# A change to a kernel

A Trainium2 kernel in raw Bass. Each change is traced through the code before it is run; then its result is given, and at the end why.

## The inputs

From the reference program:

~~~python
D_MODEL = 1024
BATCH = 1
SEQ = 512
DEPTH = 1
GRID_W = 64
CTX_LEN = 256
FF_HALF = 2816
F_GROUPS = 4
F_GROUP_DIM = 128
F_WIDTH = F_GROUPS * F_GROUP_DIM
M_HEADS = 4
M_HEAD_DIM = 256
M_WIDTH = M_HEADS * M_HEAD_DIM
CONV_K = 3
CHUNK = 128
N_ADA = 9
EPS = 1e-6
COL_F = 0
COL_Q = COL_F + F_WIDTH
COL_K = COL_Q + M_WIDTH
COL_V = COL_K + M_WIDTH
COL_O = COL_V + M_WIDTH
COL_GATES = COL_O + M_WIDTH
COL_BR = COL_GATES + 4 * M_HEADS
IN_WIDTH = COL_BR + 2 * D_MODEL
DN_HEADS = 8
DN_HEAD_DIM = 128
DN_DIM = DN_HEADS * DN_HEAD_DIM
DN_CHUNK = 64
CONV_WIDTH = 4
SGU_GROUPS = 8
SGU_GROUP_DIM = 128
SGU_DIM = SGU_GROUPS * SGU_GROUP_DIM
SGU_CHUNK = 128
N_GROUPS = 4
EXPERTS_PER_GROUP = 4
N_EXPERTS = N_GROUPS * EXPERTS_PER_GROUP
TOP_K_IN_GROUP = 2
EXPERT_FF = 256
DEEPNORM_ALPHA = (2.0 * DEPTH) ** 0.25
DEEPNORM_BETA = (8.0 * DEPTH) ** -0.25
LN_EPS = 1e-5
NORM_EPS = 1e-6
PROJ_SIZES = (3 * DN_DIM, DN_DIM, DN_HEADS, DN_HEADS, 2 * SGU_DIM, D_MODEL, D_MODEL)
def setup_inputs(seed=0):
    out = dict(first_inputs(seed))
    for name, value in second_inputs(seed + 1).items():
        if name != "x":
            out[name + "_2"] = value
    return out
def setup_inputs(seed=0):
    import zlib
    import numpy as np
    out = dict(_drawn_inputs(seed))
    spreads = {}
    factors = {'conv_b': 36.957,
     'head_g': 2.782,
     'sgu_ln_g_2': 5.486,
     'sgu_ln_b_2': 30.532,
     'router_group_b_2': 6.702,
     'router_expert_b_2': 29.398,
     'ln2_b_2': 2.851,
     'dn_norm_g_2': 2.803,
     'spatial_b_2': 2.76}
    for name, (base, spread) in spreads.items():
        noise = np.random.default_rng([zlib.crc32(name.encode()), seed]).standard_normal(out[name].shape)
        drawn = base * np.exp(spread * noise) if base else spread * noise
        out[name] = __import__('jax').numpy.asarray(drawn.astype(out[name].dtype))
    for name, factor in factors.items():
        out[name] = (out[name] * factor).astype(out[name].dtype)
    return out
~~~

## The kernel

This version passes the check below. Parts that the changes do not touch are left out, as marked.

~~~python
import contextlib
import numpy as np
import concourse.bass as bass
from concourse import mybir
F32 = mybir.dt.float32
F32R = mybir.dt.float32r
ALU = mybir.AluOpType
ACT = mybir.ActivationFunctionType
ds = bass.ds
P = 128
D = 1024
KT = D // P
T = 512
TC = 256
W = T + TC
# ... lines 16 to 18 left out
MH = 4
DH = 256
# ... lines 21 to 33 left out
ALPHA = 2.0 ** 0.25
# ... lines 35 to 40 left out
TMP = CONST + 4608
MAIN = TMP + 5 * W * 4 + 1024
# ... lines 43 to 59 left out
START = {}
_at = 0
for _n, _s, _f in STREAM:
    START[_n] = (_at, _at + _s)
# ... lines 64 to 102 left out
def slots(eng, a, b, body, straight=False):
# ... lines 104 to 154 left out
def pe_feature_major(e, p, kt, ntile, xh, xl, ctx, between=None, ready=None, half=None):
    done = None
# ... lines 157 to 164 left out
        done = three_pass(e, e.bank[2 * p + n][:, :], e.whi[p][:, at:at + P], e.wlo[p][:, at:at + P],
                          xh[:, k, 0:T], xl[:, k, 0:T], k == 0, k == kt - 1)
        if half is not None and (n, k) == (0, kt - 1):
            done.then_inc(half, 1)
    if ctx:
        for n in range(ntile):
            for k in range(kt):
                at = (n * kt + k) * P
                done = three_pass(e, e.bank[4 + p][:, n * TC:(n + 1) * TC], e.whi[p][:, at:at + P],
                                  e.wlo[p][:, at:at + P], xh[:, k, T:W], xl[:, k, T:W], k == 0, k == kt - 1)
    return done
def pe_token_major(e, p, ncol, xh, xl, ctx):
    done = None
    for t in range(NCH + (NCC if ctx else 0)):
        bank = e.bank[2 * p + t // 2] if t < NCH else e.bank[4 + p]
        out = bank[:, (t % 2) * ncol:(t % 2 + 1) * ncol]
        for k in range(KT):
# ... lines 182 to 185 left out
            done = e.nc.tensor.matmul(out, xl[:, k, tok], e.whi[p][:, col], start=False, stop=k == KT - 1)
# ... lines 187 to 189 left out
NSTRIP = 4
# ... lines 191 to 222 left out
        e, V = self.e, self.e.nc.vector
# ... lines 224 to 240 left out
    def out(self, r):
        return self.e.bank[6 + r // 2][:, (r % 2) * SLOT:(r % 2 + 1) * SLOT]
# ... lines 243 to 248 left out
    def pe(self, pe, i):
        if i > 1:
            pe.wait_ge(self.parted, PER_STEP * (i - 1))
            for r in range(PER_STEP):
                n = PER_STEP * (i - 2) + r
                last = self.turn(self.e.bank[7][:, SLOT + 4 * r:SLOT + 4 * r + 4], self.part[n % 4])
            last.then_inc(self.turned, 1)
        if i <= self.steps:
            for r in range(PER_STEP):
                pe.wait_ge(self.landed[r], 16 * i)
                if i > 1 and r == PER_STEP - 1:
                    pe.wait_ge(self.mixed, i - 1)
                self.product(self.out(r), self.ring[r]).then_inc(self.used, 1)
    def act(self, act, i):
        if i <= self.steps:
            for r in range(PER_STEP):
                n = PER_STEP * (i - 1) + r
                act.wait_ge(self.used, PER_STEP * i)
                if n >= 4:
                    act.wait_ge(self.turned, (n - 4) // PER_STEP + 1)
                self.e.nc.scalar.activation(self.part[n % 4][:, :], self.out(r), ACT.Copy).then_inc(self.parted, 1)
    def dve(self, dve, i):
        if i > 1:
            dve.wait_ge(self.turned, i - 1)
            self.shift(EARLY + PER_STEP * (i - 2), PER_STEP, self.e.bank[7][:, SLOT:SLOT + 4 * PER_STEP]
                       ).then_inc(self.mixed, 1)
        if i > self.steps:
            dve.wait_ge(self.mixed, self.steps)
            self.gains((1, 2), (0, 1, 2)).then_inc(self.chain, 1)
class FirstNorm:
    def __init__(self, e, uh, ul):
        self.e, self.uh, self.ul = e, uh, ul
# ... lines 281 to 288 left out
        self.acc, self.rstd = st.sb("acc", [P, W], TMP + 2 * W * 4), st.sb("rstd", [P, W], TMP + 4 * W * 4)
        self.t = [st.sb(f"t{r}", [P, W], TMP + r * W * 4) for r in range(4)]
        self.landed = [st.sem(f"landed{r}") for r in range(EARLY)]
        self.x_in = [st.sem(f"x_in{h}") for h in range(2)]
# ... lines 293 to 350 left out
    def act(self, act):
# ... lines 352 to 377 left out
        for k in range(KT):
# ... lines 379 to 385 left out
            for c, s in parts_of(W):
                last = nc.scalar.activation(self.t[k % 4][:, c], self.x[:, k, c], ACT.Identity,
                                            scale=e.gs[:, 0, k, s:s + 1], bias=e.mods[:, k, s:s + 1])
# ... lines 389 to 393 left out
    def dve(self, dve):
        nc, e = self.e.nc, self.e
        V = nc.vector
# ... lines 397 to 416 left out
        def scale(k):
# ... lines 418 to 448 left out
        self.acc = st.sb("run_acc", [P, w], TMP + 4 * W * 4)
        self.summed = st.sem("run_summed")
    def dve_start(self, dve):
        self.e.nc.vector.memset(self.acc[:, :], 0.0).then_inc(self.summed, 1)
    def act(self, act, y, i, p, g):
        if self.squares:
            act.wait_ge(self.e.acc_free, g + 1)
            self.e.nc.scalar.activation(self.sq[p][:, :], y, ACT.Square).then_inc(self.squared, 1)
    def dve(self, dve, y, i, p, g):
        if self.squares:
            dve.wait_ge(self.squared, i + 1)
        else:
            dve.wait_ge(self.e.acc_free, g + 1)
        dve.wait_ge(self.summed, i + 1)
        self.e.nc.vector.tensor_tensor(self.acc[:, :], self.acc[:, :], self.sq[p][:, :] if self.squares else y, ALU.add
                                       ).then_inc(self.summed, 1)
class NormFront:
    def __init__(self, e, name, w, y, uh, ul, seg, acc=None, post=None, pre=None, rstd=None, store=None):
        self.e, self.st, self.w, self.y, self.uh, self.ul = e, Stage(e, name), w, y, uh, ul
        self.acc, self.post, self.pre, self.store, self.rstd = acc, post, pre, store, rstd
        self.after = e.summed if e.block is not None else None
# ... lines 470 to 479 left out
        bank = self.e.bank[(4, 6)[n] + s]
# ... lines 481 to 493 left out
    def pe(self, pe):
        nc, e = self.e.nc, self.e
        if self.post is None:
            return
        if self.after is not None:
            pe.wait_ge(*self.after)
        for c, s in parts_of(self.w):
            last = nc.tensor.matmul(self.r(0, s), e.mean_ones[:, :], self.acc[:, c], start=True, stop=True)
        last.then_inc(self.mean_ready, 1)
        if self.pre is not None:
            pe.wait_ge(self.std_ready, 1)
            for k in range(KT):
                pe.wait_ge(self.squared, k + 1)
                for c, s in parts_of(self.w):
                    last = nc.tensor.matmul(self.r(1, s), e.mean_ones[:, :], self.sq[k % 2][:, c], start=k == 0,
                                            stop=k == KT - 1)
                last.then_inc(self.sq_summed, 1)
    def act(self, act):
# ... lines 512 to 516 left out
        if self.post is not None:
            act.wait_ge(self.mean_ready, 1)
            root(0)
            for k in range(KT):
                act.wait_ge(self.added, k + 1)
                if self.pre is None:
                    nc.scalar.activation(self.uh[:, k, :], self.t(k, 0), ACT.Copy)
                    nc.scalar.activation(self.y[:, k, :], self.t(k, 0), ACT.Copy).then_inc(self.kept, 1)
                else:
                    if k >= 2:
                        act.wait_ge(self.sq_summed, k - 1)
                    nc.scalar.activation(self.sq[k % 2][:, :], self.y[:, k, :], ACT.Square).then_inc(self.squared, 1)
# ... lines 529 to 538 left out
    def dve(self, dve):
        nc, e, y = self.e.nc, self.e, self.y
        def scale(k, gain, j, done, n):
# ... lines 542 to 544 left out
            last.then_inc(done, 1)
# ... lines 546 to 592 left out
SUMS = ("yy", "zz", "xz", "xx")
def strips(ap):
    return ap.rearrange("p (b c) -> p b c", c=NSTRIP * 64)
class NormSums:
    def __init__(self, e, name, w, y, x, j, temps_at, pick_at, banks, x_in):
        self.e, self.st, self.w, self.y, self.x, self.j, self.x_in = e, Stage(e, name), w, y, x, j, x_in
        self.acc = {q: self.st.sb(f"acc_{q}", [P, w], TMP + m * W * 4) for m, q in enumerate(SUMS)}
        self.tmp = {q: [self.st.sb(f"tmp_{q}{r}", [P, w], temps_at + (2 * m + r) * w * 4) for r in range(2)]
                    for m, q in enumerate(SUMS)}
        self.pick = self.st.sb("pick", [P, NSTRIP * P], pick_at)
        self.banks = dict(zip(SUMS, banks))
        self.pick_in, self.x_squared, self.y_squared, self.gated, self.z_squared, self.crossed, self.summed = (
            self.st.sem(n) for n in ("pick_in", "x_squared", "y_squared", "gated", "z_squared", "crossed", "summed"))
        self.sum_ready = {q: self.st.sem(f"sum_{q}") for q in SUMS}
    def sp(self, sp):
        sp.dma_start(self.pick[:, :], self.e.dram["pick"]).then_inc(self.pick_in, 16)
    def out(self, q, j):
        return self.e.bank[self.banks[q]][32 * j:32 * j + 32, 0:self.w // NSTRIP]
    def act(self, act, k, written):
        nc, r = self.e.nc, k % 2
        if k == 0:
            act.wait_ge(*self.x_in)
        if k >= 2:
            act.wait_ge(self.summed, max(1, k - 2))
        nc.scalar.activation(self.tmp["xx"][r][:, :], self.x[:, k, 0:self.w], ACT.Square).then_inc(self.x_squared, 1)
        if k == KT - 1:
            nc.scalar.activation(self.e.warm[:, :], self.e.eps[:, 0:1], ACT.Sqrt).then_inc(self.gated, 1)
        act.wait_ge(*written)
        nc.scalar.activation(self.tmp["yy"][r][:, :], self.y[:, k, 0:self.w], ACT.Square).then_inc(self.y_squared, 1)
        if k == KT - 1:
            for c, s in parts_of(self.w):
                last = nc.scalar.activation(self.tmp["zz"][r][:, c], self.y[:, k, c], ACT.Square,
                                            scale=self.e.gg[:, self.j, k, s:s + 1])
            last.then_inc(self.z_squared, 1)
            return
        act.wait_ge(self.y_squared, k + 1)
        self.gate(k).then_inc(self.gated, 1)
        act.wait_ge(self.gated, k + 1)
        nc.scalar.activation(self.tmp["zz"][r][:, :], self.y[:, k, 0:self.w], ACT.Square).then_inc(self.z_squared, 1)
    def gate(self, k):
        for c, s in parts_of(self.w):
            last = self.e.nc.scalar.activation(self.y[:, k, c], self.y[:, k, c], ACT.Copy,
                                               scale=self.e.gg[:, self.j, k, s:s + 1])
        return last
    def dve(self, dve, k, written):
        V, r = self.e.nc.vector, k % 2
        if k == 0:
            dve.wait_ge(*self.x_in)
        dve.wait_ge(*written)
        if k >= 2:
            dve.wait_ge(self.summed, max(1, k - 2))
        if k == KT - 1:
            for c, s in parts_of(self.w):
                last = V.scalar_tensor_tensor(self.tmp["xz"][r][:, c], self.y[:, k, c], self.e.gg[:, self.j, k, s:s + 1],
                                              self.x[:, k, c], ALU.mult, ALU.mult)
        else:
            dve.wait_ge(self.gated, k + 1)
            last = V.tensor_tensor(self.tmp["xz"][r][:, :], self.y[:, k, 0:self.w], self.x[:, k, 0:self.w], ALU.mult)
        last.then_inc(self.crossed, 1)
        if k == 0 or k == KT - 1:
            return
        dve.wait_ge(self.x_squared, k + 1)
        dve.wait_ge(self.z_squared, k + 1)
        dve.wait_ge(self.crossed, k + 1)
        if k >= 2:
            dve.wait_ge(self.summed, k - 1)
        for q in SUMS:
            before = self.tmp[q][0] if k == 1 else self.acc[q]
            last = V.tensor_tensor(self.acc[q][:, :], before[:, :], self.tmp[q][r][:, :], ALU.add)
        last.then_inc(self.summed, 1)
    def pe(self, pe):
        nc, e = self.e.nc, self.e
        ready = {"xx": self.x_squared, "yy": self.y_squared, "zz": self.z_squared, "xz": self.crossed}
        pe.wait_ge(self.summed, KT - 2)
        for q in ("xx", "yy", "zz", "xz"):
            for j in range(NSTRIP):
                nc.tensor.matmul(self.out(q, j), e.mean_ones[:, 0:32], strips(self.acc[q][:, :])[:, :, 64 * j:64 * j + 64],
                                 start=True, stop=False)
        for q in ("xx", "yy", "zz", "xz"):
            pe.wait_ge(ready[q], KT)
            for j in range(NSTRIP):
# ... lines 674 to 679 stand in the diff
        self.uh, self.ul, self.pre, self.g, self.store, self.joint = uh, ul, pre, g, store, joint
        self.r1, self.r2 = r1, r2
        w, sb, q = self.w, self.st.sb, self.w // NSTRIP
        self.R2, self.R1 = sb("r2s", [P, w], TMP), sb("r1s", [P, w], TMP + W * 4)
        self.sd1, self.inv1, self.a, self.b, self.c, self.d, self.sd2, self.inv2 = (
            sb(n, [P, q], TMP + 2 * W * 4 + m * W) for m, n in enumerate(
# ... lines 686 to 688 left out
        (self.chain, self.sd1_ready, self.inv1_ready, self.mean_ready, self.sd2_ready, self.inv2_ready, self.r1_psum,
         self.r2_psum, self.r1_ready, self.r2_ready, self.gated_last, self.z_ready, self.added, self.t_ready,
         self.u_ready, self.hi_ready, self.lo_ready, self.stored) = (self.st.sem(n) for n in (
             "chain", "sd1_ready", "inv1_ready", "mean_ready", "sd2_ready", "inv2_ready", "r1_psum", "r2_psum",
             "r1_ready", "r2_ready", "gated_last", "z_ready", "added", "t_ready", "u_ready", "hi_ready", "lo_ready",
# ... lines 694 to 699 left out
    def packed(self, bank, j):
        q = self.w // NSTRIP
        at = j * q if len(bank) == 1 else j % 2 * q
        return bank[j * len(bank) // NSTRIP][:, at:at + q]
    def spread(self, bank, src, done):
        for j in range(NSTRIP):
            last = self.e.nc.tensor.matmul(self.packed(bank, j), self.sums.pick[:, j * P:(j + 1) * P], src[:, :],
                                           start=True, stop=True)
        last.then_inc(done, 1)
# ... lines 709 to 715 stand in the diff
        self.spread(self.r2, self.inv2, self.r2_psum)
        pe.wait_ge(self.r1_ready, 1)
        pe.wait_ge(self.r2_ready, 1)
    def unpack(self, act, dst, bank, ready, done):
        q, n = self.w // NSTRIP, NSTRIP // len(bank)
        act.wait_ge(ready, 1)
        for m, b in enumerate(bank):
            out = dst[:, :].rearrange("p (b s c) -> p s b c", s=NSTRIP, c=64)[:, m * n:(m + 1) * n]
            src = b[:, 0:n * q].rearrange("p (s b c) -> p s b c", s=n, c=64)
            last = self.e.nc.scalar.activation(out, src, ACT.Copy)
        last.then_inc(done, 1)
    def act(self, act):
        nc, e, q = self.e.nc, self.e, self.w // NSTRIP
        p = (self.g + 1) % 2
        if self.joint:
            act.wait_ge(self.sums.sum_ready["yy"], 1)
        nc.scalar.activation(self.sd1[:, :], e.bank[self.sums.banks["yy"]][:, 0:q], ACT.Sqrt, bias=e.eps[:, 0:1]
                             ).then_inc(self.sd1_ready, 1)
        act.wait_ge(e.w_landed[p], 16 * ((self.g + 1) // 2) + 16)
        act.wait_ge(e.slot_done, self.g)
        act.wait_ge(e.w_split, self.g + 1)
        nc.scalar.activation(e.whi[p][:, :], e.raw[p][:, :], ACT.Copy).then_inc(e.w_hi, 1)
        act.wait_ge(self.mean_ready, 1)
        nc.scalar.activation(self.sd2[:, :], self.d[:, :], ACT.Sqrt, bias=e.eps[:, 0:1]).then_inc(self.sd2_ready, 1)
        self.unpack(act, self.R1, self.r1, self.r1_psum, self.r1_ready)
        if self.joint:
# ... lines 742 to 748 stand in the diff
            if k >= 2:
                act.wait_ge(self.lo_ready, k - 1)
            for c, s in parts_of(self.w):
                last = nc.scalar.activation(self.u[k % 2][:, c], self.t[k % 2][:, c], ACT.Identity,
                                            scale=e.gs[:, self.pre, k, s:s + 1],
# ... lines 754 to 756 left out
            nc.scalar.activation(self.uh[:, k, :], self.u[k % 2][:, :], ACT.Copy).then_inc(self.hi_ready, 1)
    def dve(self, dve):
        e, V, q, done = self.e, self.e.nc.vector, self.w // NSTRIP, [0]
        bank = {n: e.bank[b][:, 0:q] for n, b in self.sums.banks.items()}
        p = (self.g + 1) % 2
        def link(ins):
            done[0] += 1
            ins.then_inc(self.chain, 1)
            dve.wait_ge(self.chain, done[0])
# ... lines 766 to 768 left out
        if self.joint:
            for n in ("zz", "xz", "xx"):
                dve.wait_ge(self.sums.sum_ready[n], 1)
        link(V.tensor_tensor(self.a[:, :], bank["zz"], self.inv1[:, :], ALU.mult))
        link(V.scalar_tensor_tensor(self.b[:, :], bank["xz"], 2.0, self.a[:, :], ALU.mult, ALU.add))
        link(V.tensor_tensor(self.c[:, :], self.b[:, :], self.inv1[:, :], ALU.mult))
        V.tensor_tensor(self.d[:, :], bank["xx"], self.c[:, :], ALU.add).then_inc(self.mean_ready, 1)
        dve.wait_ge(self.sd2_ready, 1)
        V.reciprocal(self.inv2[:, :], self.sd2[:, :]).then_inc(self.inv2_ready, 1)
        dve.wait_ge(e.w_hi, self.g + 2)
        V.tensor_tensor(e.wlo[p][:, :], e.raw[p][:, :], e.whi[p][:, :].bitcast(F32), ALU.subtract).then_inc(e.w_split, 1)
# ... lines 780 to 787 stand in the diff
            V.tensor_tensor(self.ul[:, k, :], self.u[k % 2][:, :], self.uh[:, k, :].bitcast(F32), ALU.subtract
                            ).then_inc(self.lo_ready, 1)
        dve.wait_ge(self.r1_ready, 1)
        z(0)
        for k in range(KT):
            dve.wait_ge(self.z_ready, k + 1)
# ... lines 794 to 808 left out
def ffn(e, name, up, down, w, htiles, uh, ul, y, hid_at, front=None, late_load=None, cond=None, sums=None):
# ... lines 810 to 817 left out
    e.summed = (running.summed, KT + 1) if sums is None else None
    e.res_in = None
# ... lines 820 to 822 left out
    with block_of(e) as block:
        @block.sync
        def _(sp):
# ... lines 826 to 835 left out
            if late_load is not None:
# ... lines 837 to 839 left out
                sp.wait_ge(e.slot_done, START[f"{up}1"][1])
# ... lines 841 to 843 left out
            if late_load is not None:
                sp.wait_ge(late_load[2], 16)
                sp.wait_ge(sums.pick_in, 16)
# ... lines 847 to 851 left out
        def _(pe):
            if front is not None:
                front.pe(pe)
            for half in range(2):
                def up_slot(nm, i, p, g, ih, gh, ready=None):
                    pe_slot_begin(e, pe, g)
                    pe_feature_major(e, p, KT, 2, uh, ul, ctx, ready=ready).then_inc(e.slot_done, 1)
# ... lines 859 to 874 left out
                def down_slot(nm, i, p, g, ih, gh, ready=None):
                    pe_slot_begin(e, pe, g)
                    pe_feature_major(e, p, htiles, 1, hh, hl, ctx, ready=ready).then_inc(e.slot_done, 1)
# ... lines 878 to 883 left out
        def _(act):
            if front is not None:
                front.act(act)
            for half in range(2):
                def silu_slot(nm, i, p, g, ih, gh):
                    act.wait_ge(e.slot_done, g + 1)
# ... lines 890 to 896 left out
                    nc.scalar.activation(tile_at(hh, i), v[p][:, :], ACT.Copy).then_inc(hi_ready, 1)
# ... lines 898 to 911 left out
        def _(dve):
            if front is not None:
                front.dve(dve)
                dve.wait_ge(e.slot_done, a + 1)
            if running is not None:
                running.dve_start(dve)
            for half in range(2):
# ... lines 919 to 939 left out
                def out_slot(nm, i, p, g, ih, gh):
                    dve.wait_ge(e.slot_done, g + 1)
# ... lines 942 to 964 left out
class Product:
    def __init__(self, seg, pe_body, act_body=None, dve_body=None, ready=None, act_start=None, dve_start=None,
                 sp_start=None, sp_end=None, stages=(), straight=False, pe_end=None):
        self.straight, self.pe_end = straight, pe_end
        self.seg, self.pe_body, self.act_body, self.dve_body, self.ready = seg, pe_body, act_body, dve_body, ready
        self.act_start, self.dve_start, self.sp_start, self.sp_end, self.stages = (
            act_start, dve_start, sp_start, sp_end, stages)
# ... lines 972 to 982 left out
        def body(nm, i, p, g, ih, gh, ready=None):
# ... lines 984 to 1198 left out
        self.e, self.st, self.XF, self.yh, self.yl, self.uh, self.ul = e, Stage(e, "four"), XF, yh, yl, uh, ul
# ... lines 1200 to 1243 left out
    def act(self, act):
        nc, e = self.e.nc, self.e
        for n in range(8):
            act.wait_ge(self.ab_psum, n + 1)
            nc.scalar.activation(self.AB[:, n // 4, n % 4, :], e.bank[n % 2][:, 0:FH], ACT.Copy
                                 ).then_inc(self.ab_ready, 1)
        for gc in range(4):
            act.wait_ge(self.y_part, 3 * gc + 3)
            nc.scalar.activation(self.yh[:, gc, :], self.y[gc % 2][:, :], ACT.Copy).then_inc(self.hi_ready, 1)
    def dve(self, dve):
        nc, e = self.e.nc, self.e
        for gc in range(4):
            dve.wait_ge(self.y_psum, gc + 1)
            rows = self.y[gc % 2][:, :].rearrange("p (r q) -> p r q", q=GRID)
            half, mirror = e.bank[4 + gc % 2][:, 0:FH], e.bank[4 + gc % 2][:, FH:T]
            nc.vector.tensor_copy(rows[:, :, 0:FQ], half.rearrange("p (r q) -> p r q", q=FQ)).then_inc(self.y_part, 1)
            nc.vector.tensor_copy(rows[:, 0, FQ:GRID], mirror[:, FQ - 3::-1]).then_inc(self.y_part, 1)
            nc.vector.tensor_copy(rows[:, 1:T // GRID, FQ:GRID],
                                  mirror[:, T - FH - 1:FQ - 3:-1].rearrange("p (r q) -> p r q", q=FQ - 2)
                                  ).then_inc(self.y_part, 1)
            dve.wait_ge(self.y_part, 3 * gc + 3)
            dve.wait_ge(self.hi_ready, gc + 1)
            nc.vector.tensor_tensor(self.yl[:, gc, :], self.y[gc % 2][:, :], self.yh[:, gc, :].bitcast(F32), ALU.subtract
                                    ).then_inc(self.lo_ready, 1)
# ... lines 1268 to 1329 left out
    def pe(self, pe):
        e, R, n = self.e, 36, NCH + NCC
        pe.wait_ge(self.rows_ready, 1)
        for m, (rows, bank, at) in enumerate(((self.LF, 6, 0), (self.B, 6, n * R), (self.GR, 7, 0))):
            for c in range(n):
                last = e.nc.tensor.matmul(e.bank[bank][:, at + c * R:at + (c + 1) * R], rows[0:R, c * P:(c + 1) * P],
                                          e.ident[0:R, 0:R], start=True, stop=True)
        last.then_inc(self.col_psum, 1)
# ... lines 1338 to 1345 left out
def scan(e, Q, K, V, C, S, HT, RM, LF, GC, AE, DEC, SEL, MASK, tnum_at, four):
# ... lines 1347 to 1362 left out
    RD = [st.sb(f"rd{r}", [P, 2, MH], tnum_at + 2 * 4128 + r * 32) for r in range(2)]
# ... lines 1364 to 1378 left out
    with block_of(e) as block:
# ... lines 1380 to 1391 left out
        def _(pe):
# ... lines 1393 to 1414 left out
            def unit(g, h):
# ... lines 1416 to 1431 left out
                if upd[g]:
                    pe.wait_ge(kw_done, g + 1)
                    before = MH * count(upd, g) + h
# ... lines 1435 to 1463 left out
        def _(act):
            def keep(n):
# ... lines 1466 to 1468 left out
                nc.scalar.activation(out, e.bank[2 + n % 4][:, :].rearrange("p (m c) -> p m c", c=P), ACT.Copy,
                                     scale=DH ** -0.5).then_inc(kept, 1)
            def weigh(g):
# ... lines 1472 to 1478 left out
                if upd[g]:
# ... lines 1480 to 1483 left out
                    for h in range(MH):
                        last = nc.scalar.activation(KW[g % 2][:, h, :].rearrange("p (t c) -> p t c", c=P),
                                                    K[:, 2 * h:2 * h + 2, c:c + P], ACT.Copy,
                                                    scale=WM[:, h, end:end + 1])
# ... lines 1488 to 1499 left out
            def settle(g):
# ... lines 1501 to 1503 left out
                for h in range(MH):
                    last = nc.scalar.activation(HT[:, ch, h * DH:(h + 1) * DH], TN[r][:, h, 0:DH], ACT.Copy,
                                                scale=RD[r][:, 1, h:h + 1])
# ... lines 1507 to 1543 left out
        def _(dve):
            done = [0]
# ... lines 1546 to 1617 left out
class TurnGate:
    def __init__(self, e, name, x, heads, rstd, gain, gate, oh, ol, factor=None):
        self.e, self.st, self.heads, self.wide, self.factor = e, Stage(e, name), heads, D // heads, factor
        self.x, self.rstd, self.gain, self.gate, self.oh, self.ol = x, rstd, gain, gate, oh, ol
# ... lines 1622 to 1628 left out
    def dve_norm(self, dve):
        nc, done = self.e.nc, [0]
        def link(ins):
            done[0] += 1
            ins.then_inc(self.chain, 1)
            dve.wait_ge(self.chain, done[0])
# ... lines 1635 to 1665 left out
    def pe(self, pe, i):
        e = self.e
        pe.wait_ge(self.scaled, 1)
        if i:
            pe.wait_ge(self.v_ready, 2 * i)
        for n in range(2):
            for c in range(NCH):
                cols = slice((2 * i + n) * P, (2 * i + n + 1) * P)
                last = e.nc.tensor.transpose(e.bank[6 + n][:, c * P:(c + 1) * P], self.x[:, c, cols], e.ident[:, :])
            last.then_inc(self.turned, 1)
    def act(self, act, i):
        for n in range(2):
            act.wait_ge(self.v_ready, 2 * i + n + 1)
            self.e.nc.scalar.activation(tile2(self.oh, i, n), self.v[n][:, :], ACT.Copy).then_inc(self.hi_ready, 1)
    def dve(self, dve, i):
        nc = self.e.nc
        if i:
            dve.wait_ge(self.lo_ready, 2 * i)
        for n in range(2):
            dve.wait_ge(self.turned, 2 * i + n + 1)
            nc.vector.scalar_tensor_tensor(self.v[n][:, :], self.e.bank[6 + n][:, :], self.gain(i, n),
                                           tile2(self.gate, i, n), ALU.mult, ALU.mult).then_inc(self.v_ready, 1)
        for n in range(2):
            dve.wait_ge(self.hi_ready, 2 * i + n + 1)
            nc.vector.tensor_tensor(tile2(self.ol, i, n), self.v[n][:, :], tile2(self.oh, i, n).bitcast(F32),
                                    ALU.subtract).then_inc(self.lo_ready, 1)
# ... lines 1692 to 1695 left out
def product_act(e, seg, xh, xl, out, func, bias=None, norm=None, norm_ready=None, **more):
    def pe_body(pe, p, i, ready):
        return pe_feature_major(e, p, KT, 2, xh, xl, False, between=norm and (lambda: norm.pe(pe, i)), ready=ready)
    def act_body(act, i, p, g):
        if norm is not None:
            norm.act(act, i)
        act.wait_ge(e.slot_done, g + 1)
        for n in range(2):
            b = {} if bias is None else {"bias": column_of(e, PARAM_AT[bias], i, n)}
            last = e.nc.scalar.activation(tile2(out, i, n), e.bank[2 * p + n][:, :], func, **b)
        last.then_inc(e.acc_free, 1)
    def start(eng):
        eng.wait_ge(e.acc_free, norm_ready)
# ... lines 1709 to 1715 left out
def product_gate(e, seg, kt, xh, xl, gate, ready=None):
    def dve_start(dve):
        dve.wait_ge(e.acc_free, START[seg][0])
    def dve_body(dve, i, p, g):
        dve.wait_ge(e.slot_done, g + 1)
        for n in range(2):
            t = tile2(gate, i, n)
            last = e.nc.vector.tensor_tensor(t, t, e.bank[2 * p + n][:, :], ALU.mult)
        last.then_inc(e.acc_free, 1)
    return Product(seg, lambda pe, p, i, ready: pe_feature_major(e, p, kt, 2, xh, xl, False, ready=ready),
                   dve_body=dve_body, dve_start=dve_start, ready=ready)
def product_gate_split(e, seg, xh, xl, gate, other, yh, yl, ready=None, pe_last=None, act_last=None):
# ... lines 1728 to 1730 left out
    def dve_start(dve):
        dve.wait_ge(e.acc_free, START[seg][0])
    last_slot = START[seg][1] - START[seg][0] - 1
    def act_body(act, i, p, g):
        if act_last is not None and i == last_slot:
            act_last(act)
        act.wait_ge(v_ready, 1 + i)
        for n in range(2):
            last = nc.scalar.activation(tile2(yh, i, n), e.bank[2 * p + n][:, :], ACT.Copy)
        last.then_inc(hi_ready, 1)
    def dve_body(dve, i, p, g):
        dve.wait_ge(e.slot_done, g + 1)
        acc = [e.bank[2 * p + n][:, :] for n in range(2)]
        for n in range(2):
            last = nc.vector.tensor_tensor(acc[n], acc[n], tile2(gate, i, n), ALU.mult)
        last.then_inc(t_ready, 1)
        dve.wait_ge(t_ready, 1 + i)
        for n in range(2):
            last = nc.vector.tensor_tensor(acc[n], acc[n], tile2(other, i, n), ALU.add)
        last.then_inc(v_ready, 1)
        dve.wait_ge(hi_ready, 1 + i)
        for n in range(2):
            last = nc.vector.tensor_tensor(tile2(yl, i, n), acc[n], tile2(yh, i, n).bitcast(F32), ALU.subtract)
        last.then_inc(e.acc_free, 1)
    def pe_body(pe, p, i, ready):
        if pe_last is not None and i == last_slot:
            pe_last(pe)
        return pe_feature_major(e, p, KT, 2, xh, xl, False, ready=ready)
    run = Product(seg, pe_body, act_body=act_body, dve_body=dve_body, dve_start=dve_start, ready=ready, stages=(st,),
                  straight=pe_last is not None)
    return run, lambda eng, k: eng.wait_ge(e.acc_free, START[seg][0] + k // 2 + 1)
def product_out_sums(e, seg, xh, xl, out, res_in, res, res_src, res_after, sums, ready):
    def sp_start(sp):
        sp.wait_ge(e.slot_done, res_after)
        sp.dma_start(res[:, :, :], res_src).then_inc(res_in, 16)
        sums.sp(sp)
    def sp_end(sp):
        sp.wait_ge(res_in, 16)
# ... lines 1769 to 1789 stand in the diff
    st = Stage(e, seg)
    res_in = st.sem("res_in")
    running = RunningSum(e, st, T, squares)
    def sp_start(sp):
        sp.wait_ge(e.slot_done, res_after)
        sp.dma_start(res[:, :, :], res_src).then_inc(res_in, 16)
    def sp_end(sp):
        sp.wait_ge(res_in, 16)
    def act_body(act, i, p, g):
        for n in range(2):
            running.act(act, tile2(out, i, n), 2 * i + n, n, g)
    def dve_start(dve):
        ready(dve, KT - 1)
        running.dve_start(dve)
        if not squares:
            dve.wait_ge(res_in, 16)
    def dve_body(dve, i, p, g):
        dve.wait_ge(e.slot_done, g + 1)
        for n in range(2):
            if squares:
                last = e.nc.vector.tensor_copy(tile2(out, i, n), e.bank[2 * p + n][:, :])
            else:
                last = e.nc.vector.scalar_tensor_tensor(tile2(out, i, n), tile2(res, i, n), ALPHA,
                                                        e.bank[2 * p + n][:, :], ALU.mult, ALU.add)
        last.then_inc(e.acc_free, 1)
        for n in range(2):
            running.dve(dve, tile2(out, i, n), 2 * i + n, n, g)
    return Product(seg, lambda pe, p, i, ready: pe_feature_major(e, p, KT, 2, xh, xl, False, ready=ready),
                   act_body=act_body, dve_body=dve_body, sp_start=sp_start, sp_end=sp_end, dve_start=dve_start,
                   ready=ready, stages=(st,)), running.acc
class DeltaRows:
# ... lines 1821 to 1832 left out
    def act_rows(self, act):
# ... lines 1834 to 1841 left out
        nc.scalar.activation(t2[:, :], t1[:, :], ACT.Exp, scale=-1.0).then_inc(self.exp_ready, 1)
# ... lines 1843 to 1851 left out
    def dve_rows(self, dve):
        nc, R, x, t1, zero = self.e.nc, self.R, self.x, self.t1, self.zero
        done = [0]
        def link(ins):
            done[0] += 1
            ins.then_inc(self.chain, 1)
            dve.wait_ge(self.chain, done[0])
# ... lines 1859 to 1894 left out
def project_delta(e, xh, xl, QF, KF, KT_, VT, GR, RQ, CN, CK, front, rows, at, R, SEL, COL, GL, LMASK, DMASK, areas, reload):
# ... lines 1896 to 1925 left out
    LM0, PB, KD, KBE, S, X1, XT1, QK1, QK2, N1, WT, VN = (
        halves(n, units) for n in ("lm0", "pb", "kd", "kbe", "s", "x1", "xt1", "qk1", "qk2", "n1", "wt", "vn"))
    N, X, XT, QK, LM = (N0, N1), (X0, X1), (XT0, XT1), (QK0, QK1, QK2), (LM0, LM1)
# ... lines 1929 to 1938 left out
    def wait(eng, name, n):
        if n > 0:
            eng.wait_ge(s[name], n)
# ... lines 1942 to 1953 left out
    with block_of(e) as block:
# ... lines 1955 to 1972 left out
        def _(pool):
# ... lines 1974 to 1986 left out
            def scale(c, x):
# ... lines 1988 to 2202 left out
        def _(act):
# ... lines 2204 to 2206 left out
            def begin(i):
# ... lines 2208 to 2210 left out
                for n in range(2):
# ... lines 2212 to 2215 left out
                    nc.scalar.activation(con[n][:, :], e.bank[2 * p + n][:, :], ACT.Copy,
                                         scale=column_of(e, conv_w + 72, i, n)).then_inc(con_done, 1)
# ... lines 2218 to 2260 left out
            def inter(c, x):
                wait(act, "i_psum", 2 * c + x + 1)
                wait(act, "scaled", 2 * c + x + 1)
                for n in range(4):
                    h = 4 * x + n
                    last = nc.scalar.activation(VT[:, c, h, :], head(out_banks[x][0], n), ACT.Copy,
                                                scale=COL[:, c, 2, h:h + 1])
# ... lines 2268 to 2537 left out
    def pe(self, pe, i):
        pe.wait_ge(self.w_ready, 1)
        if i == 0:
            pe.wait_ge(*self.rows_ready)
        for n in range(2):
            g = 2 * i + n
            if i:
                pe.wait_ge(self.t_ready, g - 1)
            for c in range(NCH):
                last = self.e.nc.tensor.matmul(self.e.bank[6 + n][:, c * P:(c + 1) * P],
                                               self.VT[:, c, g * P:(g + 1) * P], self.wm[:, g, :],
                                               start=True, stop=True)
            last.then_inc(self.mixed, 1)
    def act(self, act, i):
        for n in range(2):
            act.wait_ge(self.v_ready, 2 * i + n + 1)
            self.e.nc.scalar.activation(self.gh[:, 2 * i + n, :], self.v[n][:, :], ACT.Copy
                                        ).then_inc(self.hi_ready, 1)
# ... lines 2556 to 2576 left out
        self.e, self.st, self.yh, self.yl, self.ready = e, Stage(e, "late"), yh, yl, None
        self.X, self.XR, self.LN1 = X, XR, LN1
# ... lines 2579 to 2840 left out
        done = [0]
        V = nc.vector
# ... lines 2843 to 2911 left out
        V, done = self.e.nc.vector, [0]
# ... lines 2913 to 2922 left out
def moe(e, lead, late):
# ... lines 2924 to 2964 left out
    with block_of(e) as block:
# ... lines 2966 to 3141 left out
        def _(dve):
# ... lines 3143 to 3156 left out
            def gate(x):
                b, j = x // EPG, x % EPG
                dve.wait_ge(silu_done, x + 1)
                dve.wait_ge(xb_in[b % 2], 16 * (b // 2) + 16)
                if x >= 2:
                    dve.wait_ge(pe_turn, x - 1)
                nc.vector.scalar_tensor_tensor(h[x % 2][:, :], sil[x % 2][:, :], XB[b % 2][:, D + j:D + j + 1],
                                               e.bank[x % 2][:, EFF:2 * EFF], ALU.mult, ALU.mult).then_inc(gate_done, 1)
# ... lines 3165 to 3355 left out
def setup(nc, dram):
# ... lines 3357 to 3370 left out
    e.gs, e.gg = resident("gs", [P, 3, KT, 2]), resident("gg", [P, 3, KT, 2])
    e.ident, e.ones, e.mean_ones = (resident(n, [P, P]) for n in ("ident", "ones", "mean_ones"))
    e.one_col, e.eps, e.warm = resident("one_col", [P, 1]), resident("eps", [P, 2]), resident("warm", [P, 1])
    e.bank = [nc.alloc_psum_tensor(f"bank{b}", [P, 512], F32) for b in range(8)]
    e.w_landed = [nc.alloc_semaphore(f"w_landed{p}") for p in range(2)]
    e.w_hi, e.w_split, e.slot_done, e.acc_free = (
        nc.alloc_semaphore(n) for n in ("w_hi", "w_split", "slot_done", "acc_free"))
    return e
def program(nc, dram):
    e = setup(nc, dram)
    uh = nc.alloc_sbuf_tensor_at("uh_a", [P, KT, W], F32R, offset=MAIN + 24576)
    ul = nc.alloc_sbuf_tensor_at("ul_a", [P, KT, W], F32R, offset=MAIN + 49152)
# ... lines 3383 to 3385 left out
    with one_block(e):
        lat_in = Stage(e, "late_in")
        loaded = lat_in.sem("loaded")
        sums = NormSums(e, "s2", W, y, xr, 0, MAIN + 49152, TMP + 4 * W * 4, (6, 7, 1, 3), (loaded, 16))
# ... lines 3390 to 3392 left out
        uh, ul = at("uh_m", [P, KT, W], 24576, F32R), at("ul_m", [P, KT, W], 49152, F32R)
        n2 = JoinedNorm(e, "n2", sums, uh, ul, 1, START["gates"][0], MAIN + 74752, (e.bank[0], e.bank[2]),
                        (e.bank[4], e.bank[5]), store=dram["h1"])
        K, V, Q = at("K", [P, KT, W], 74752), at("V", [P, NCH + NCC, D + MH], 99328), at("Q", [P, KT, T], 124032)
# ... lines 3397 to 3402 left out
        project_1(e, uh, ul, K, Q, V, XF, bias_tok, n2, rows)
    SEL, MASK = at("SEL", [36, MH * P], 8192), at("MASK", [P, 2 * P], 10240)
    C = [at(f"C{n}", [P, 2, DH + 1], 24576 + n * 2080) for n in range(2 * MH)]
    S, HT = at("S", [P, NCH, MH, P], 41216), at("HT", [P, NCH, D], 58368)
    uh, ul = at("uh_r", [P, KT, T], 24576, F32R), at("ul_r", [P, KT, T], 40960, F32R)
    yfh, yfl = at("yfh", [P, 4, T], 107520, F32R), at("yfl", [P, 4, T], 115712, F32R)
    four = Fourier(e, XF, yfh, yfl, MAIN + 74752, MAIN + 20480, uh, ul)
    with one_block(e):
        scan(e, Q, K, V, C, S, HT, RM, LF, GC, AE, DEC, SEL, MASK, MAIN + 49408, four)
        O, GF, GM = at("O", [P, KT, T], 74752), at("GF", [P, KT, T], 91136), at("GM", [P, KT, T], 123904)
        mh, ml = at("mh", [P, KT, T], 0, F32R), at("ml", [P, KT, T], 74752, F32R)
        yh, yl = at("yh", [P, KT, T], 24576, F32R), at("yl", [P, KT, T], 40960, F32R)
        Y1, XR = at("Y1", [P, KT, T], 91136), at("XR1", [P, KT, T], 107520)
        RS = at("RS", [P, NCH * MH], 57344)
        norm = TurnGate(e, "hn", HT, MH, RS, lambda i, n: column_of(e, PARAM_AT["head_g"], i, n), O, mh, ml)
        mixed, mixed_ready = product_gate_split(e, "w_mproj", mh, ml, GM, GF, yh, yl,
# ... lines 3419 to 3425 stand in the diff
                     product_act(e, "wgf", uh, ul, GF, ACT.Sigmoid, "bgf", norm=norm, norm_ready=START["wo"][1],
                                 straight=True),
                     product_act(e, "wgm", uh, ul, GM, ACT.Sigmoid, "bgm"),
# ... lines 3429 to 3435 stand in the diff
        xh, xl = at("xh", [P, KT, T], 0, F32R), at("xl", [P, KT, T], 16384, F32R)
        p3 = NormFront(e, "p3", T, Y2, xh, xl, "gates2", acc=acc, post=(2, Y1), store=dram["h1"])
        QF, KF = at("QF", [P, DNH, T], 32768), at("KF", [P, DNH, T], 49152)
        VT, KT_ = at("VTD", [P, NCH, DNH, P], 65536), at("KTD", [P, NCH, DNH, P], 81920)
        GR2 = at("GR2", [P, T], 98304)
        R, SEL8 = at("R", [DNH, 4, T], 109056), at("SEL8", [DNH, DNH * P], 117248)
        LMASK, DMASK = at("LMASK", [P, 7 * P], 121344), at("DMASK", [P, 2 * P], 124928)
        COL, GL = at("COL", [P, NCH, 4, DNH], 125952), at("GL", [P, DNH, NCH], 126464)
        RQ, CN, CK = (at(n, [P, NCH, DNH], 126592 + m * 128) for m, n in enumerate(("RQ", "CN", "CK")))
        rows = DeltaRows(e, GR2, R, SEL8, COL, GL, MAIN + 126976)
# ... lines 3446 to 3453 left out
        project_delta(e, xh, xl, QF, KF, KT_, VT, GR2, RQ, CN, CK, p3, rows, MAIN + 100352, R, SEL8, COL, GL, LMASK, DMASK,
# ... lines 3455 to 3460 left out
    def reloaded(eng, k):
        eng.wait_ge(back_in[k // 2], 32)
    with one_block(e):
# ... lines 3464 to 3480 left out
        X, XR, LN1 = at("X2", [P, NCH, D], 114944), at("XR2", [P, KT, T], 65536), at("LN1", [P, 2 * D], 106688)
        late = OutRows(e, yh, yl, X, XR, LN1, MAIN + 131328)
        mixed, late.ready = product_gate_split(e, "w_sgu", gh, gl, GS, GD, yh, yl,
                                               ready=lambda pe, k: pe.wait_ge(space.lo_ready, k + 1),
                                               pe_last=late.pe_first, act_last=late.act_first)
# ... lines 3486 to 3499 left out
~~~

## The check

Each version is built for the chip and then run in the instruction-level simulator with its race detector on. The run must end, and the outputs must be finite and agree with the reference within bounds. A version can fail by a data race, a semaphore race, a deadlock, NaN or inf, wrong values, a read of memory that it has not written, or a refusal by the build. The simulator fills memory that was never written with NaN and refuses most reads of bytes that still belong to an earlier tile. The race detector takes semaphore waits and drains, with what follows from them, as order. Queue order serves between TensorE's matmuls and transposes, except in the row-tile case below; on another engine it does not order a compute instruction's write after an earlier compute instruction's read, whatever the distance. It also counts as data races, when nothing orders them, two engines on one PSUM bank and 32-partition quadrant, reads included; two matmuls from different row tiles of one tiling mode into one bank and quadrant; and two Pool instructions in which different Q7 cores both read or both write the same 16 partitions, the cores being counted from each operand's start partition. A wait on an engine's compute instruction covers its earlier compute instructions. Most reads of SBUF or PSUM bytes last written under another tensor's name are refused, padding included.

## Change 1, to the kernel above

~~~diff
--- before.py
+++ after.py
@@ -674,6 +674,74 @@
                 last = nc.tensor.matmul(self.out(q, j), e.mean_ones[:, 0:32],
                                         strips(self.tmp[q][1][:, :])[:, :, 64 * j:64 * j + 64], start=False, stop=True)
             last.then_inc(self.sum_ready[q], 1)
+class BankSums(NormSums):
+    FOLD = KT - 3
+    def before(self, eng, k):
+        if k == 0:
+            eng.wait_ge(*self.x_in)
+        if k >= 3:
+            eng.wait_ge(self.summed, min(k - 2, self.FOLD))
+    def place(self, q, k):
+        return self.e.bank[self.banks[q]][:, :] if k == 0 else self.tmp[q][k % 2][:, :]
+    def act(self, act, i, p, g):
+        nc, e = self.e.nc, self.e
+        for k in (2 * i, 2 * i + 1):
+            self.before(act, k)
+            nc.scalar.activation(self.place("xx", k), self.x[:, k, 0:T], ACT.Square).then_inc(self.x_squared, 1)
+        if i == KT // 2 - 1:
+            nc.scalar.activation(e.warm[:, :], e.eps[:, 0:1], ACT.Sqrt)
+        act.wait_ge(e.slot_done, g + 1)
+        for n in range(2):
+            nc.scalar.activation(self.place("yy", 2 * i + n), e.bank[2 * p + n][:, :], ACT.Square
+                                 ).then_inc(self.y_squared, 1)
+        for n in range(2):
+            k = 2 * i + n
+            nc.scalar.activation(self.place("zz", k), e.bank[2 * p + n][:, :], ACT.Square,
+                                 scale=e.gg[:, self.j, k, 0:1]).then_inc(self.z_squared, 1)
+        if i < KT // 2 - 1:
+            self.gates(i, p).then_inc(e.acc_free, 1)
+    def gates(self, i, p):
+        for n in range(2):
+            last = self.e.nc.scalar.activation(self.y[:, 2 * i + n, :], self.e.bank[2 * p + n][:, :], ACT.Copy,
+                                               scale=self.e.gg[:, self.j, 2 * i + n, 0:1])
+        return last
+    def last_gates(self, act, p):
+        self.gates(KT // 2 - 1, p).then_inc(self.e.acc_free, 1)
+    def dve(self, dve, i, p, g):
+        V, e = self.e.nc.vector, self.e
+        for k in (2 * i, 2 * i + 1):
+            self.before(dve, k)
+            dve.wait_ge(e.slot_done, g + 1)
+            V.scalar_tensor_tensor(self.place("xz", k), e.bank[2 * p + k % 2][:, :], e.gg[:, self.j, k, 0:1],
+                                   self.x[:, k, 0:T], ALU.mult, ALU.mult).then_inc(self.crossed, 1)
+        for k in (2 * i, 2 * i + 1):
+            if k == 0 or k > self.FOLD:
+                continue
+            for done in (self.x_squared, self.y_squared, self.z_squared, self.crossed):
+                dve.wait_ge(done, k + 1)
+            if k >= 2:
+                dve.wait_ge(self.summed, k - 1)
+            for q in SUMS:
+                bank = e.bank[self.banks[q]][:, :]
+                last = V.tensor_tensor(self.acc[q][:, :] if k == self.FOLD else bank, bank, self.tmp[q][k % 2][:, :],
+                                       ALU.add)
+            last.then_inc(self.summed, 1)
+    def pe(self, pe):
+        nc, e = self.e.nc, self.e
+        ready = {"xx": self.x_squared, "yy": self.y_squared, "zz": self.z_squared, "xz": self.crossed}
+        pe.wait_ge(self.summed, self.FOLD)
+        for q in ("xx", "yy", "zz", "xz"):
+            for j in range(NSTRIP):
+                nc.tensor.matmul(self.out(q, j), e.mean_ones[:, 0:32], strips(self.acc[q][:, :])[:, :, 64 * j:64 * j + 64],
+                                 start=True, stop=False)
+        for q in ("xx", "yy", "zz", "xz"):
+            for r in range(2):
+                pe.wait_ge(ready[q], KT - 1 + r)
+                for j in range(NSTRIP):
+                    last = nc.tensor.matmul(self.out(q, j), e.mean_ones[:, 0:32],
+                                            strips(self.tmp[q][r][:, :])[:, :, 64 * j:64 * j + 64], start=False,
+                                            stop=r == 1)
+            last.then_inc(self.sum_ready[q], 1)
 class JoinedNorm:
     def __init__(self, e, name, sums, uh, ul, pre, g, ring_at, r1, r2, store=None, joint=True):
         self.e, self.st, self.sums, self.w, self.y, self.x = e, Stage(e, name), sums, sums.w, sums.y, sums.x
@@ -709,7 +777,7 @@
     def pe(self, pe):
         if self.joint:
             pe.wait_ge(self.sums.pick_in, 16)
-        pe.wait_ge(self.e.acc_free, self.g)
+            pe.wait_ge(self.e.acc_free, self.g)
         pe.wait_ge(self.inv1_ready, 1)
         self.spread(self.r1, self.inv1, self.r1_psum)
         pe.wait_ge(self.inv2_ready, 1)
@@ -742,7 +810,10 @@
             act.wait_ge(self.sums.y_squared, KT)
             act.wait_ge(self.sums.z_squared, KT)
             act.wait_ge(self.sums.crossed, KT)
-        self.sums.gate(KT - 1).then_inc(self.gated_last, 1)
+        if self.joint:
+            self.sums.gate(KT - 1).then_inc(self.gated_last, 1)
+        else:
+            self.sums.last_gates(act, p)
         self.unpack(act, self.R2, self.r2, self.r2_psum, self.r2_ready)
         for k in range(KT):
             act.wait_ge(self.t_ready, k + 1)
@@ -780,8 +851,10 @@
         def z(k):
             if k >= 2:
                 dve.wait_ge(self.added, k - 1)
-            if k == KT - 1:
+            if self.joint and k == KT - 1:
                 dve.wait_ge(self.gated_last, 1)
+            if not self.joint and k == KT - 2:
+                dve.wait_ge(e.acc_free, self.g)
             V.tensor_tensor(self.z[k % 2][:, :], self.y[:, k, 0:self.w], self.R1[:, :], ALU.mult).then_inc(self.z_ready, 1)
         def lo(k):
             dve.wait_ge(self.hi_ready, k + 1)
@@ -1769,21 +1842,13 @@
         sp.wait_ge(sums.pick_in, 16)
     def act_start(act):
         ready(act, KT - 1)
-    def act_body(act, i, p, g):
-        for n in range(2):
-            sums.act(act, 2 * i + n, (e.acc_free, g + 1))
     def dve_start(dve):
         ready(dve, KT - 1)
-    def dve_body(dve, i, p, g):
-        dve.wait_ge(e.slot_done, g + 1)
-        for n in range(2):
-            last = e.nc.vector.tensor_copy(out[:, 2 * i + n, :], e.bank[2 * p + n][:, :])
-        last.then_inc(e.acc_free, 1)
-        for n in range(2):
-            sums.dve(dve, 2 * i + n, (e.acc_free, g + 1))
     def pe_body(pe, p, i, ready):
+        if i >= 2:
+            pe.wait_ge(sums.crossed, 2 * i - 2)
         return pe_feature_major(e, p, KT, 2, xh, xl, False, ready=ready)
-    return Product(seg, pe_body, act_body=act_body, dve_body=dve_body, sp_start=sp_start, sp_end=sp_end,
+    return Product(seg, pe_body, act_body=sums.act, dve_body=sums.dve, sp_start=sp_start, sp_end=sp_end,
                    act_start=act_start, dve_start=dve_start, ready=ready, stages=(sums.st,), straight=True,
                    pe_end=sums.pe)
 def product_out(e, seg, xh, xl, out, res, res_src, res_after, squares, ready):
@@ -3419,7 +3484,7 @@
                                                 ready=lambda pe, k: pe.wait_ge(norm.lo_ready, k + 1))
         back_in = Stage(e, "h1_in")
         res_in = back_in.sem("res_in")
-        sums = NormSums(e, "s3", T, Y1, XR, 1, MAIN + 123904, TMP + 12288, (4, 5, 6, 7), (res_in, 16))
+        sums = BankSums(e, "s3", T, Y1, XR, 1, MAIN + 123904, TMP + 12288, (4, 5, 6, 7), (res_in, 16))
         out = product_out_sums(e, "w_out", yh, yl, Y1, res_in, XR, dram["h1"], START["w_four"][1], sums, mixed_ready)
         products(e, [product_act(e, "wo", uh, ul, O, ACT.Sigmoid, "bo", act_start=norm.act_norm, dve_start=norm.dve_norm,
                                  ready=lambda pe, k: pe.wait_ge(four.u_in, 32)),
@@ -3429,7 +3494,8 @@
                      product_gate(e, "w_four", 4, yfh, yfl, GF), mixed, out])
         back_in.close()
     uh, ul = at("uh_b", [P, KT, T], 0, F32R), at("ul_b", [P, KT, T], 16384, F32R)
-    n3 = JoinedNorm(e, "n3", sums, uh, ul, 2, START["gu_b0"][0], MAIN + 123904, (e.bank[0],), (e.bank[1],), joint=False)
+    n3 = JoinedNorm(e, "n3", sums, uh, ul, 2, START["gu_b0"][0], MAIN + 123904, (e.bank[2 * (START["gu_b0"][0] % 2)],),
+                    (e.bank[2 * (START["gu_b0"][0] % 2) + 1],), joint=False)
     Y2 = at("Y2", [P, KT, T], 107520)
     with one_block(e):
         acc = ffn(e, "fb", "gu_b", "dn_b", T, HTILES, uh, ul, Y2, MAIN + 32768, front=n3)
~~~

### Trace

1. The hunks in order.
 - New class `BankSums`: sums of squares accumulate in banks 4, 5, 6, 7 (`place` at k=0), temporaries `tmp[q][k%2]`, fold into `acc[q]` at k = 5. It drives `x_squared`, `y_squared`, `z_squared`, `crossed`, `summed`, `acc_free`.
 - `JoinedNorm.pe`: the wait on `acc_free >= g` stays only when `joint`.
 - `JoinedNorm.act`: non-joint calls `last_gates(act, p)`, which reads two banks of the last slot and increments `acc_free`.
 - `JoinedNorm.dve`: `z(6)` waits `acc_free >= g` when not joint.
 - `product_out_sums`: bodies become `sums.act`/`sums.dve`; `pe_body` waits on `crossed`.
 - `program`: `BankSums` replaces `NormSums`; r1, r2 of n3 become banks 2*(g%2) and 2*(g%2)+1.

2. Slots and banks. In `w_out` each slot has 2 output tiles in banks `2*p+n`, p = g % 2, four slots i = 0..3. With G = START["gu_b0"][0], the last w_out slot is G-1 if w_out directly precedes gu_b0 (the old non-joint `acc_free >= self.g` wait agrees). Its p is (G-1)%2 = (G+1)%2, which equals `p = (self.g + 1) % 2` in `JoinedNorm.act`. So `last_gates` reads banks 2*((G+1)%2)+n, and r1, r2 are the other pair, 2*(G%2) and +1. These are disjoint, and disjoint from banks 4..7.

3. First trip, i=0. ACT: `before(0)` waits `x_in`; Square x[0] goes to bank `banks["xx"]`. SUMS order is yy, zz, xz, xx, so yy=4, zz=5, xz=6, xx=7. All are fp32 with 512 columns, a legal 4-byte PSUM write. The question is whether banks 6 and 7 are still in use by w_mproj, whose `norm` used banks 6+n in wgf only. Those TurnGate transposes were read by DVE before `v_ready`; `hi_ready`/`lo_ready` then feed w_mproj. The start `ready(act, KT - 1)` waits `acc_free >= START["w_mproj"][0] + 4`, the end of w_mproj. That increment came from DVE after everything earlier on DVE, and a wait covers an engine's earlier ones. Banks 4 and 5 belong to ctx, unused here; `four` used 4+gc%2 earlier, likewise behind. Closed. k=1 goes to `tmp["xx"][1]`.

4. ACT then waits `slot_done >= g+1` and squares banks 2p, 2p+1 into bank 4 (k=0) and tmp yy[1], then zz into bank 5 and tmp zz[1], then `gates` writes y[0], y[1] and increments `acc_free` on the second. Meanwhile DVE also waits `slot_done >= g+1` and runs `scalar_tensor_tensor` reading `e.bank[2 * p + k % 2]`. Does anything order ACT's read of bank 2p against DVE's read of bank 2p? ACT reads bank 2p in yy, zz and gates; DVE reads it for xz after `before(dve, k)` and `slot_done`. Between them there is no wait: DVE's first part waits only `x_in` or `summed` and `slot_done`, and ACT's part waits the same. ACT waits on none of DVE's `crossed` within the slot, nor DVE on `z_squared` before the xz products.

5. The rule for that pair. The check counts two engines on one PSUM bank and 32-partition quadrant as a data race, reads included; the Trainium skill (PSUM page) also says that ScalarE-read with VectorE-read of one bank and quadrant raises the collision. Both engines read all 128 partitions of bank 2p in the same slot. At i=0, g: DVE's k=0 read of bank 2p and ACT's yy n=0 read of bank 2p are both released by one semaphore, `slot_done >= g+1`, with no edge either way. Candidate edges are tested: `summed` is 0 at the i=0 products and `before` does not wait on it for k<3; `x_in` is a DMA; `x_squared` is waited on by DVE only in the later fold, after the xz products. The pair is unordered.

6. Could `Product`'s wrapper order them? Its `body` lines are left out, but it calls the ACT and DVE bodies on separate engines. The per-slot splitting work (`w_hi` and `w_split`, both on GpSimd) passes through left-out `slots`, around rather than between these instructions inside a body. A wait before both bodies on the same engine orders ACT's earlier slot work with DVE, not the two reads in the bodies; unless ACT's whole body were to precede DVE's, which the printed lines do not state. The old code let ACT start only after DVE's copy, via `(e.acc_free, g + 1)`, and DVE alone read the bank, so no such pair existed. A reader-reader pair on one bank is therefore new here.

7. The fold, middle trip i=1, k=2,3. DVE adds `bank, tmp` to the bank for q of banks 4..7: one PSUM input and one SBUF input, legal. DVE waits all four counts >= k+1. For k=1: bank 4 written by ACT at k=0, waited by `y_squared >= 2`. Closed. `before(k=3)` waits summed >= 1, so tmp[1] is free; k=2 uses tmp[0], first written at k=2, no earlier owner as k=0 lives in the bank. The last: k=7 waits min(5,5)=5 and k=6 waits 4; tmp[0] at k=4 consumed by summed 4, tmp[1] at k=5 by summed 5. At i=2 the ACT loop for k=5 waits summed >= 3, which the slot-1 fold provides; at i=3 k=7 waits 5, from the slot-2 fold, which needs only ACT's slot-2 work. No cycle.

8. PE ordering in w_out. `pe_body` at i>=2 waits `crossed >= 2i-2`, covering DVE's read of slot i-2's banks; the ACT side comes through `acc_free` presumably in `pe_slot_begin`, left out. `sums.pe` starts after `summed >= 5`, and matmuls into banks 4..7 after DVE's last read of those banks at the fold into `acc`; PE then writes row strips 32*j with start=True. ACT's write to those banks was at k=0. Closed.

9. n3. `spread` into r1, banks of slot G-2: PE lacks the `acc_free` wait, but `inv1_ready` comes from DVE after `sd1_ready`, from ACT after slot G-2's reads, and DVE's own xz reads precede. Closed. `last_gates` on ACT reads the last banks after DVE's xz reads of them; ACT waited `mean_ready` from DVE earlier, so these are ordered. `z(6)` waits `acc_free >= G`, incremented on the second gate and covering the first. For k<6 y comes from gates followed by later ACT increments. Closed.

10. Weighing. The remaining spots close: deadlock, stale temporaries and bank ownership. Step 5 stays open: ACT's squares and gates and DVE's products read banks 2p and 2p+1 in the same slot, released together by `slot_done`, with nothing between. This holds on every schedule and every slot and is met at slot 0 of w_out. Forecast: a PSUM bank conflict reported as a data race.

Verdict before the run: it fails with a data race (chance of passing: 5 in 100).

### Result

The version failed with a data race.

~~~text
PsumBankConflict: PSUM bank conflict (core 0): Activation READ(bank2) and the earlier DVE READ(bank2) both use PSUM bank 2, partitions 0-31, and nothing orders them: the earlier instruction is DVE instruction #710 and engine Activation is only synchronized with DVE instructions through #709.
Prior Instruction I-9347 : DVE TensorScalarPtr wait:S[slot_done]>=74 out=[dt.float32@bank6_set:[[512, 128], [1, 512]]] in=[dt.float32@bank2_set:[[512, 128], [1, 512]], dt.float32@gg_58_set+16:[[48, 128], [1, 1]], dt.float32@XR1_7345_set:[[4096, 128], [1, 512]]] op0=AluOpType.mult reverse0=False op1=AluOpType.mult reverse1=False apply_transpose=False is_tensor_scalar_addr=False is_scalar_tensor_tensor=True is_tensor_tensor_scan=False negate_second_output=False  update:S[s3_crossed]++1
Current Instruction I-9067 : ACT Activation wait:S[slot_done]>=74 out=[dt.float32@bank4_set:[[512, 128], [1, 512]]] in=[dt.float32@bank2_set:[[512, 128], [1, 512]], 0, 1, 0] func=ActivationFunctionType.Square  update:S[s3_y_squared]++1
~~~

## Trying a fix

Step 5 found it. The conflict on bank2 is between the `place("yy", ...)` Square, updating `s3_y_squared`, and the `scalar_tensor_tensor`, updating `s3_crossed`; both wait only for slot_done>=74. ACT's first read of each bank needs the matching `crossed` count, which also orders its later zz and gate reads.

~~~diff
--- before.py
+++ after.py
@@ -693,4 +693,5 @@
         act.wait_ge(e.slot_done, g + 1)
         for n in range(2):
+            act.wait_ge(self.crossed, 2 * i + n + 1)
             nc.scalar.activation(self.place("yy", 2 * i + n), e.bank[2 * p + n][:, :], ACT.Square
                                  ).then_inc(self.y_squared, 1)
~~~

DVE reads each product bank once, so counts 2i+1 and 2i+2 put all ACT reads behind it. DVE's products for slot i need only folds of earlier slots and `slot_done`, and its fold follows both products, so no cycle appears. Later `crossed` increments are ordered after the counted ones. The remaining risk is a second fault in the reworked `acc_free` hand-over to `n3` or in left-out slot code. Chance of passing: 80 in 100.

The patched version passed the check.

The pass confirms that the `crossed` waits order each pair of reads and close no cycle; the patched version was not run on a chip. The patch cures the fault and keeps the change: both engines still read the product banks, now one after the other on each bank. Two "only" claims are too narrow: "both wait only for slot_done>=74" and "need only folds of earlier slots and `slot_done`". In slot 0 `before` also waits for `x_in`, which orders neither engine against the other.

## Why change 1 failed

The deciding rule, given in the check and the Trainium skill's PSUM page, is that two engines on one bank and quadrant must be ordered, reads included.

In the original, ACT's work on `y` waited on `(e.acc_free, g + 1)`, after DVE's copy, and only DVE read the product banks.

A chip can be harmed too: the Trainium skill measured ScalarE-read with VectorE-read raising the collision error and mostly returning wrong data when they overlap. This kernel on a chip: not run.

The trace in hindsight. The forecast was right, by the true cause: steps 4 and 5 hold and decide the case. Step 7 is false in one clause: the slot-2 fold "needs only ACT's slot-2 work", but it also waits for `crossed`, which DVE increments in that slot; the absence of a cycle still holds, in the patched version too. Step 6 is loose where it says that the old code let ACT start only after DVE's copy: the Square of `x` stood before `act.wait_ge(*written)`, and the work on `y` came after it. Step 6 left the `Product` wrapper open because its lines are left out, and the message settles that it did not order this pair. Step 8's ACT side ("presumably in `pe_slot_begin`") rested on a left-out line. Step 2's assumption that `w_out` directly precedes `gu_b0` was a conditional, and step 9's account of `inv1_ready` rests on a left-out line too; the patched version's pass agrees with all three but prints none of these lines. Step 7's "no earlier owner" holds only among the sums: the bytes of `tmp` from `MAIN + 123904` were `GM` before, and `ready(act, KT - 1)` and `ready(dve, KT - 1)` put the writes after its last reads in `w_mproj`. Step 10 is too wide in naming the gates for every slot: in the last slot they run in `last_gates`, which step 9 shows to be ordered after DVE's reads; the squares conflict in every slot.

To carry over. When an intermediate copy out of a PSUM bank is removed so that ScalarE and VectorE both read the matmul result, check that waits, directly or through another engine, order their reads of each bank and quadrant: one shared release such as `slot_done` orders neither engine, and read against read counts.
